# A change to a kernel

A Trainium2 kernel in raw Bass. Each change is traced through the code before it is run; then its result is given, and at the end why.

## The inputs

From the reference program:

~~~python
D_MODEL = 1024
BATCH = 1
SEQ = 512
DEPTH = 1
DEC_BATCH = 8
DEC_SEQ = 4
PAST_LEN = 2048
PAGE_SIZE = 128
HEAD_DIM = 64
N_MLSTM_HEADS = 8
N_NSA_HEADS = 8
N_KV_HEADS = 2
GQ = N_NSA_HEADS // N_KV_HEADS
MLSTM_W = N_MLSTM_HEADS * HEAD_DIM
NSA_W = N_NSA_HEADS * HEAD_DIM
MIX_WIDTH = MLSTM_W + NSA_W
KV_W = N_KV_HEADS * HEAD_DIM
MLSTM_CHUNK = 64
MLSTM_CONV = 4
CMP_BLOCK = 32
SEL_BLOCK = 64
SEL_TOPK = 16
WINDOW = 512
NSA_QBLOCK = 64
N_BUCKETS = 32
MAX_DISTANCE = 128
D_FF = 2688
FFN_CONV = 3
ALPHA = (2.0 * DEPTH) ** 0.25
BETA = (8.0 * DEPTH) ** -0.25
LN_EPS = 1e-5
IN_SIZES = (2 * MLSTM_W, MLSTM_W, MLSTM_W, N_MLSTM_HEADS, N_MLSTM_HEADS,
            NSA_W, KV_W, KV_W, KV_W, KV_W, KV_W, KV_W, 3 * N_NSA_HEADS)
IN_WIDTH = sum(IN_SIZES)
kernel_name = "hymba_mlstm_nsa_convffn_decode_step"
~~~

The reference program's inputs, by name, type and shape:

~~~text
x_prompt: float32 [1, 512, 1024]
x_sample: float32 [8, 4, 1024]
cache_nsa_kv: float32 [160, 128, 4, 2, 64]
cache_win_kv: float32 [8, 512, 2, 2, 64]
state_mlstm_c: float32 [8, 8, 64, 64]
state_mlstm_n: float32 [8, 8, 64]
state_mlstm_m: float32 [8, 8]
state_mlstm_conv: float32 [8, 3, 1024]
state_ffn_conv: float32 [8, 2, 5376]
page_table: int32 [8, 16]
w_in: float32 [1024, 3368]
b_in: float32 [3368]
mlstm_conv_w: float32 [4, 1024]
mlstm_conv_b: float32 [1024]
mlstm_norm_w: float32 [512]
nsa_pool_w: float32 [2, 32, 2]
rel_bias: float32 [32, 8]
w_out: float32 [1024, 1024]
ln1_w: float32 [1024]
ln1_b: float32 [1024]
w_up: float32 [1024, 5376]
b_up: float32 [5376]
ffn_conv_w: float32 [3, 5376]
ffn_conv_b: float32 [5376]
w_down: float32 [2688, 1024]
b_down: float32 [1024]
ln2_w: float32 [1024]
ln2_b: float32 [1024]
~~~

## The kernel

This version passes the check below. Parts that the changes do not touch are left out, as marked.

~~~python
import math
from contextlib import ExitStack
import numpy as np
import concourse.bass as bass
from concourse import mybir
F32 = mybir.dt.float32
F32R = mybir.dt.float32r
I32 = mybir.dt.int32
ALU = mybir.AluOpType
ACT = mybir.ActivationFunctionType
AX = mybir.AxisListType.X
D = 1024
KD = D // 128
T = 512
QT = T // 128
# ... lines 16 to 19 left out
NT = T + NS
HALF = T // 2
H, HD = 8, 64
# ... lines 23 to 36 left out
PAIRS, LAG = QT * 2 * GQ, 2
# ... lines 38 to 49 left out
Z_MQ, Z_MK, Z_MO, Z_MV = 11, 15, 19, 23
# ... lines 51 to 57 left out
COL, NCOL = table(("b_in", ZT), ("mconv_w", 32), ("mconv_b", 8), ("norm_w", 4), ("ln1_w", 8), ("ln1_b", 8),
                  ("b_up", UP), ("fconv_w", 3 * UP), ("fconv_b", UP), ("b_down", 8), ("ln2_w", 8), ("ln2_b", 8))
C128, NC128 = table(("ident", 128), ("causal", 128), ("avg", 128), ("ones", 128), ("hblk", 8), ("onehot", 580),
# ... lines 61 to 68 left out
def constants():
    f = np.float32
    p = np.arange(128)
    c = {"ident": np.eye(128), "causal": np.where(p[None, :] >= p[:, None], 0, NEG), "avg": np.full((128, 128), 1 / D),
# ... lines 73 to 159 left out
def layer(nc, a):
    with ExitStack() as ctx:
# ... lines 162 to 165 left out
        def large(suffix, dt):
            return [(name + suffix, shape, dt) for name, shape in (
# ... lines 168 to 171 left out
                ("mixt", [128, KD, NT]),
# ... lines 173 to 176 left out
        xt, zt, wring, whi_f, mixt, arena = (sb(*t) for t in large("", F32))
# ... lines 178 to 196 left out
        var = sb("var", [128, 32])
        epsc = sb("epsc", [128, 1])
# ... lines 199 to 205 left out
        bank = [q4[i // 2][:, i % 2, :] for i in range(8)]
# ... lines 207 to 212 left out
        def vec(name, i, p0=0, p1=128):
            n = COL[name][0] + i
            return col[p0:p1, n:n + 1]
# ... lines 216 to 218 left out
        ident, causal, avg, ones = k128("ident"), k128("causal"), k128("avg"), k128("ones")
        tv = arena[:, 0:2080].rearrange("p (i h c) -> p i h c", i=QT, h=H)
        tk = arena[:, 2080:4640].rearrange("p (i c) -> p i c", i=QT + 1)
        tkv = arena[:, 4640:7200].rearrange("p (i k c) -> p i k c", i=QT + 1, k=4)
        tb = arena[:, 7200:11296].rearrange("p (h x) -> p h x", h=H)
        flat_mixt = mixt[:, :, :].rearrange("p k c -> p (k c)")
# ... lines 225 to 235 left out
        rows = mixt[0:40, 0:4, :].rearrange("p k c -> p (k c)")[:, 0:2048].rearrange("p (s c) -> p s c", s=2)
        hc = zt[:, Z_MV:Z_MV + 4, :].rearrange("p k c -> p (k c)")[:, 0:2048].rearrange("p (j h d) -> p j h d", j=4, h=H)
# ... lines 238 to 306 left out
        xt_lo, mixt_lo, zt_lo = xt_r, mixt_r, zt_r
        arena_hi = wide(arena_r)
        mix_hi = [arena_r[:, n:n + 4 * NT].rearrange("p (k c) -> p k c", k=4) for n in (0, 4640)]
# ... lines 310 to 319 left out
        x_hi, x_lo, m_hi, m_lo = sem("x_hi"), sem("x_lo"), sem("m_hi"), sem("m_lo")
# ... lines 321 to 334 left out
        ml_st, ml_ce, ml_v, ml_cb, ml_n, ml_wv = (sem(n) for n in ("ml_st", "ml_ce", "ml_v", "ml_cb", "ml_n", "ml_wv"))
        ml_sd, ml_hn, ml_t, ml_mx = (sem(n) for n in ("ml_sd", "ml_hn", "ml_t", "ml_mx"))
# ... lines 337 to 387 left out
        def bc(ap, n):
            return ap.unsqueeze(len(ap.shape)).broadcast_to(list(ap.shape) + [n])
# ... lines 390 to 393 left out
        def high(eng, out, src):
            return eng.activation(out, src, ACT.Copy)
        def low(eng, out, src, hi):
            return eng.tensor_tensor(out, src, hi.bitcast(F32), ALU.subtract)
        def split_hi(act, i):
# ... lines 399 to 402 left out
            high(act, whi[:, i % 2, 0:w], wring[:, i % RING, 0:w]).then_inc(w_hi, 1)
        def split_lo(dve, i):
            dve.wait_ge(w_hi, i + 1)
            w = ITEMS[i][2]
            low(dve, wring_r[:, i % RING, 0:w], wring[:, i % RING, 0:w],
# ... lines 408 to 484 left out
        def _(sp):
# ... lines 486 to 510 left out
            for n in range(ZT):
# ... lines 512 to 518 left out
                if n == Z_MO + 1:
# ... lines 520 to 533 left out
            sp.wait_ge(np_mx, QT)
            sp.dma_start(n0, a["n0"]).then_inc(sd_in, 16)
            sp.wait_ge(ml_ce, QT)
            sp.dma_start(a["out_c_p"], carried[:, QT % 2]).then_inc(st_cp, 16)
            sp.wait_ge(ml_mx, 4)
# ... lines 539 to 568 left out
        def _(pool):
# ... lines 570 to 588 left out
            for s in range(2):
                pool.tensor_copy(by_block(rows[0:8, s]).rearrange("p (q t) c -> p q t c", q=2),
                                 bc(by_head(ident[0:8, 0:8]), 128)).then_inc(ml_rc, 1)
            pool.wait_ge(ml_rc, 2)
            def masked_rows(c):
# ... lines 594 to 596 left out
                pool.tensor_tensor(by_block(rows[32:40, c % 2]).rearrange("p (q t) c -> p q t c", q=2),
                                   gm_neg[:, 128 * c:128 * c + 128].unsqueeze(1).unsqueeze(1).broadcast_to([8, 2, 4, 128]),
                                   bc(by_head(ident[32:40, 32:40]), 128), ALU.mult).then_inc(ml_r, 1)
# ... lines 600 to 607 left out
            pool.wait_ge(tok_k_ev, 2 * (QT + 1))
            pool.wait_ge(stored, 16 * 3)
            for i in range(QT):
                pool.wait_ge(tok_v_ev, i + 1)
                pool.tensor_tensor(wv[:, i, :, :], tv[:, i, :, :], bc(emp[:, 64 + 8 * i:72 + 8 * i], HD + 1),
# ... lines 613 to 620 left out
            for t in range(4):
                c3 = ctv[:, t, :].rearrange("p (b e) -> p b e", b=NB)
                pool.tensor_tensor(c3, c3, bc(scb[:, 8 * t:8 * t + 8], HD), ALU.mult).then_inc(sd_cm, 1)
# ... lines 624 to 632 left out
        def _(act):
            def link(ins):
                step(act, "act", ins)
            act.dma_start(col[:, :], a["cols"]).then_inc(consts, 16)
            def x_high(k):
                act.wait_ge(xin[k // 2], 16)
                high(act, arena_hi[:, k, :], xt[:, k, :]).then_inc(x_hi, 1)
# ... lines 640 to 651 left out
            def conv_rows(m):
# ... lines 653 to 660 left out
                act.activation(u[:, 3:515].rearrange("p (c t) -> p c t", c=2), q4[n % 2][:, :, 0:HALF],
                               ACT.Identity, bias=vec("b_in", n))
                act.activation(us[:, :, 3:7], q4[n % 2][:, 1, HALF:HALF + NS].rearrange("p (b t) -> p b t", b=NB),
                               ACT.Identity, bias=vec("b_in", n)).then_inc(z_act, 1)
            def sigmoid_rows(n):
                if n == Z_G:
                    dst, src, b = gsig[:, :], q4[n % 2][G_N:G_N + 24], vec("b_in", n, G_N, G_N + 24)
                else:
                    dst, src, b = zt[:, n, :], q4[n % 2], vec("b_in", n)
                act.activation(dst[:, 0:T].rearrange("p (c t) -> p c t", c=2), src[:, :, 0:HALF],
                               ACT.Sigmoid, bias=b)
                act.activation(dst[:, T:NT], src[:, 1, HALF:HALF + NS], ACT.Sigmoid, bias=b).then_inc(z_act, 1)
# ... lines 673 to 704 left out
            def window_exp(g):
                act.wait_ge(nw_x, g + 1)
                act.activation(sw, sw, ACT.Exp, bias=st[:, 0:1], accum_out=st[:, 1:2]).then_inc(nw_e, 1)
            def cmp_exp_d(p):
                act.wait_ge(nc_x, p + 1)
                act.activation(pc, pc, ACT.Exp, bias=st[:, 4:5], accum_out=st[:, 5:6]).then_inc(nc_e, 1)
# ... lines 711 to 714 left out
            def selected_exp(p):
                act.wait_ge(ns_x, p + 1)
                act.activation(score[:, p, :], score[:, p, :], ACT.Exp, bias=st[:, 8:9],
# ... lines 718 to 758 left out
            for n in range(ZT):
# ... lines 760 to 768 left out
                if n == Z_G or Z_MO <= n < Z_MO + 4:
# ... lines 770 to 776 left out
                if n == 1:
                    act.wait_ge(g_pre, 1)
                    link(act.activation(lnb[:, :], gf, ACT.Abs))
                    link(act.activation(lnb[:, :], lnb[:, :], ACT.Exp, scale=-1.0))
                    act.activation(lnb[:, :], lnb[:, :], ACT.Ln, bias=1.0).then_inc(g_ln, 1)
# ... lines 782 to 784 left out
                if n == 4:
# ... lines 786 to 788 left out
                    act.activation(emp[:, 0:32], gcol[:, 32:64], ACT.Exp, scale=-1.0)
# ... lines 790 to 792 left out
            def token_columns(i):
                n = 128 if i < QT else NS
                act.wait_ge(tok_t, 3 * i + 2)
                act.activation(tk[0:n, i, :], bank[3][0:n, :], ACT.Copy, scale=QS).then_inc(tok_k_ev, 1)
# ... lines 797 to 802 left out
            def cmp_probs_t(i):
                act.wait_ge(np_ct, i + 1)
                if i >= 1:
                    act.wait_ge(np_o, i)
                act.activation(cpt, bank[7][:, 128:256], ACT.Copy).then_inc(np_cv, 1)
            def probs(m):
                w, slot = 128 * (m // 8) + 128, m % 3
                act.wait_ge(np_x, m + 1)
                for g in range(NG):
                    v = pb[:, slot, g, 0:w]
                    act.activation(v, v, ACT.Exp, bias=mxs[:, 4 + slot, g:g + 1],
                                   accum_out=dens[:, slot, g:g + 1]).then_inc(np_e, 1)
            def probs_t(m):
                w = 128 * (m // 8) + 128
                if m >= 2:
                    act.wait_ge(np_pv, m - 1)
                for g in range(NG):
                    act.wait_ge(np_t, NG * m + g + 1)
                    act.activation(ptb[:, m % 2, g, 0:w], bank[4 + g][:, 0:w], ACT.Copy).then_inc(np_te, 1)
            for m in range(PAIRS + LAG):
                i, c = m // 8, m % 8
                if m < 2:
                    for n in ((0, 1, 2), (3, 4))[m]:
                        token_columns(n)
                if m == 2:
                    act.wait_ge(np_kv, 1)
                    act.activation(kcp, bank[6][:, 0:16], ACT.Copy).then_inc(np_kvs, 1)
                if 2 < m < 4 * QT + 2 and m % 4 == 3:
                    act.wait_ge(ml_x, (m - 3) // 4 + 1)
                    act.activation(wx, wx, ACT.Exp).then_inc(ml_w, 1)
                if m >= LAG:
                    probs_t(m - LAG)
                if m < PAIRS:
                    probs(m)
                if m < PAIRS and c == 5:
# ... lines 838 to 845 stand in the diff
            for i in range(2):
                split_hi(act, I_OUT + i)
            act.wait_ge(sd_x, 1)
            act.activation(gmk, gmk, ACT.Exp)
            act.wait_ge(sd_x, 2)
            act.activation(s32[:, 64:96], s32[:, 32:64], ACT.Exp).then_inc(sd_e, 1)
            act.wait_ge(sd_pe, 5)
            act.activation(at_sb, bank[4][0:32, 0:256], ACT.Copy).then_inc(sd_at, 1)
# ... lines 854 to 861 stand in the diff
                shift = norm_rows[n][0]
                act.activation(shift[:, 0:T].rearrange("p (c t) -> p c t", c=2), q4[2][:, :, 0:HALF], ACT.Copy, scale=float(KD))
                act.activation(shift[:, T:NT], q4[2][:, 1, HALF:HALF + NS], ACT.Copy, scale=float(KD)).then_inc(ln_act, 1)
            def squared(base, m):
                act.wait_ge(ln_d, shifted_rows(base // KD, m))
                if m >= 2:
                    act.wait_ge(ln_a, (KD - 1) * (base // KD) + m - 1)
                act.activation(norm_rows[base // KD][2 if m == 0 else 3], xt[:, m, :], ACT.Square).then_inc(ln_q, 1)
            def raw_high(m):
                act.activation(raw_hi[:, m, 0:NT], xt[:, m, :], ACT.Identity, scale=vec("ln1_w", m)).then_inc(rw_hi, 1)
            def root(n):
                act.wait_ge(ln_dve, 2 * n + 1)
                act.activation(tok5[:, :], tok5[:, :], ACT.Sqrt, bias=epsc[:, :]).then_inc(ln_act, 1)
            for m in range(KD):
                if m == 1:
                    shifted(0)
                    squared(0, 0)
                    raw_high(0)
                    high(act, raw_hi[:, :, NT], col[:, COL["ln1_w"][0]:COL["ln1_w"][0] + KD])
                    high(act, raw_hi[:, :, NT + 1], col[:, COL["ln1_b"][0]:COL["ln1_b"][0] + KD]).then_inc(rw_hi, 1)
                split_hi(act, I_OUT + m + 2)
                if m >= 1:
                    squared(0, m)
                    raw_high(m)
            act.wait_ge(hist, 16)
            act.wait_ge(st_n, 16)
            act.wait_ge(prep, 4)
            def gelu(i):
                act.wait_ge(f_conv, 2 * i + 1)
                t = tf[:, 2 * i % 4, 0:560]
                act.activation(t, t, ACT.Gelu_apprx_tanh).then_inc(f_gelu, 1)
            def gated_hi(i):
                act.wait_ge(f_done, i + 1)
                high(act, f_hi_of(i), zt[:, i, :]).then_inc(f_hi, 1)
            for n in range(UP):
# ... lines 897 to 914 left out
                act.activation(u[:, 2:514], t[:, 0:T], ACT.Identity, bias=b, scale=-1.0)
                act.activation(us[:, :, 2:6], t[:, T:NT].rearrange("p (b t) -> p b t", b=NB), ACT.Identity,
                               bias=b, scale=-1.0).then_inc(f_u, 1)
                act.wait_ge(f_u, n + 1)
                act.activation(tf[:, n % 4, 0:560], u[:, 0:560], ACT.Identity, bias=vec("fconv_b", n),
                               scale=vec("fconv_w", n)).then_inc(f_one, 1)
# ... lines 921 to 941 left out
            act.activation(s4[:, 0:1], epsc[:, :], ACT.Sqrt)
            root(1)
            for m in range(KD):
                act.wait_ge(ln_u, m + 1)
                act.activation(xt[:, m, :], xt[:, m, :], ACT.Identity, bias=vec("ln2_b", m),
                               scale=vec("ln2_w", m)).then_inc(ln_y, 1)
        @block.vector
        def _(dve):
            def link(ins):
                step(dve, "dve", ins)
            def x_low(k):
                dve.wait_ge(x_hi, k + 1)
                low(dve, xt_lo[:, k, :], xt[:, k, :], arena_hi[:, k, :]).then_inc(x_lo, 1)
# ... lines 955 to 960 left out
            dve.memset(epsc[:, :], EPS)
            def rows_conv(m):
# ... lines 963 to 966 left out
                link(dve.tensor_scalar(t, u[:, 0:568], vec("mconv_w", m), vec("mconv_b", m), ALU.mult, ALU.add))
                for j in range(1, 3):
                    link(dve.scalar_tensor_tensor(out=t, in0=u[:, j:568 + j], scalar=vec("mconv_w", 8 * j + m),
# ... lines 970 to 973 left out
                dve.scalar_tensor_tensor(out=t, in0=u[:, 3:571], scalar=vec("mconv_w", 24 + m),
                                         in1=t, op0=ALU.mult, op1=ALU.add).then_inc(conv_done, 1)
            def rows_out(n):
                dve.wait_ge(w_used, n + 1)
                s2 = QS if Z_NQ <= n < Z_NQ + 4 else 1.0
                dve.tensor_scalar(zt[:, n, 0:T].rearrange("p (c t) -> p c t", c=2), q4[n % 2][:, :, 0:HALF],
                                  vec("b_in", n), s2, ALU.add, ALU.mult)
                dve.tensor_scalar(zt[:, n, T:NT], q4[n % 2][:, 1, HALF:HALF + NS], vec("b_in", n), s2,
                                  ALU.add, ALU.mult).then_inc(z_dve, 1)
            def gates_in():
                dve.wait_ge(w_used, Z_G + 1)
                dve.wait_ge(gl_set, 2)
                for dst, p in ((gi, G_I), (gf, G_F)):
                    src, b = q4[Z_G % 2][p:p + 8], vec("b_in", Z_G, p, p + 8)
# ... lines 988 to 999 left out
            def gate_maxima():
# ... lines 1001 to 1003 left out
                dve.tensor_tensor(ga[:, 512:544].rearrange("p (c h) -> p c h", h=H), bc(gm[:, 127:T:128], H),
                                  ident[0:8, 0:8].unsqueeze(1).broadcast_to([8, QT, H]), ALU.mult)
# ... lines 1006 to 1044 left out
            def gate_over_sum(g, k, c):
                link(dve.reciprocal(st[:, c + 2:c + 3], st[:, c + 1:c + 2]))
# ... lines 1047 to 1091 left out
            def select(p):
# ... lines 1093 to 1100 left out
                for u in range(QUADS):
                    s3 = score[:, p, 512 * u:512 * u + 512].rearrange("p (n c) -> p n c", n=8)
                    dve.tensor_tensor_reduce(out=s3, in0=s3, in1=bc(left[:, 8 * u:8 * u + 8], PAST // NBLK), scale=1.0,
# ... lines 1104 to 1173 left out
            def token_columns(i):
                dve.wait_ge(tok_t, 3 * i + 1)
                if i < QT:
# ... lines 1177 to 1179 left out
            def cmp_scores(i):
# ... lines 1181 to 1192 left out
                dve.tensor_tensor(v, v, bc(cmx, n), ALU.subtract).then_inc(np_cx, 1)
            def cmp_probs(i):
# ... lines 1195 to 1198 left out
                link(dve.reciprocal(gsc, den[:, 0:8]))
                link(dve.tensor_tensor(gsc, gsc, gcol[:, 96 + 24 * i:104 + 24 * i], ALU.mult))
                dve.tensor_tensor(v, v, bc(gsc, 4 * i + 4), ALU.mult).then_inc(np_cp, 1)
            def logits(m):
# ... lines 1203 to 1207 left out
                for g in range(NG):
                    ins = dve.tensor_tensor_reduce(out=pb[:, slot, g, 0:w], in0=bank[g][:, 0:w],
                                                   in1=tb[:, GQ * g + j, 384 - 128 * i:512], scale=1.0, scalar=-3e38,
# ... lines 1211 to 1213 left out
            def gated(m):
                i, k, j, slot = m // 8, m // 4 % 2, m % 4, m % 3
                dve.wait_ge(np_e, NG * m + 2)
                link(dve.reciprocal(dens[:, 4 + slot, :], dens[:, slot, :]))
# ... lines 1218 to 1221 left out
            def mixed(i):
                dve.wait_ge(np_pv, 8 * i + 8)
                dve.tensor_copy(mixt[:, 4:8, 128 * i:128 * i + 128],
# ... lines 1225 to 1232 left out
            def carry(c):
# ... lines 1234 to 1239 left out
                link(dve.tensor_tensor(comb, by_token_row(0, 260, 4), bc(by_head(emp[:, 96 + 8 * c:104 + 8 * c]), HD + 1),
                                       ALU.mult))
                link(dve.tensor_tensor(made, kept, bc(rescale[:, 4 * c:4 * c + 4].rearrange("p (b t) -> p b t", b=2), HD + 1),
# ... lines 1243 to 1249 left out
            def divided(c):
# ... lines 1251 to 1260 left out
                link(dve.reciprocal(r, d))
                hv = hc[:, c, :, :].rearrange("p (t q) d -> p q t d", q=2)
                ins = dve.tensor_tensor(hv, num[:, :, :, 0:HD], bc(r, HD), ALU.mult)
# ... lines 1264 to 1268 left out
            def centred_heads(c):
                hv, s8 = hc[:, c, :, :], s4[:, 0:8]
                link(dve.tensor_reduce(s8, hv, AX, ALU.add))
                link(dve.scalar_tensor_tensor(out=hv, in0=bc(s8, HD), scalar=-1.0 / HD, in1=hv,
                                              op0=ALU.mult, op1=ALU.add))
            def head_variance(c):
                link(dve.tensor_tensor(sq, hc[:, c, :, :], hc[:, c, :, :], ALU.mult))
                dve.tensor_reduce(var[:, 8 * c:8 * c + 8], sq, AX, ALU.add).then_inc(ml_n, 1)
            mlstm = (decay, carry, products, divided)
            dve.wait_ge(g_em, 1)
            for q in range(2):
                p = slice(64 * q, 64 * q + 64)
                ins = dve.tensor_copy(rescale[p].rearrange("p (c t) -> p c t", t=4),
                                      emp[p, 128:160].rearrange("p (c t q) -> p q c t", t=4, q=2)[:, q])
            link(ins)
            for g in range(GROUPS):
                dve.tensor_copy(mixt[:, 4:8, T + 16 * g:T + 16 * g + 16], mixd[:, g])
            dve.wait_ge(prep, 3)
            dve.wait_ge(tb_in, 16)
            for m in range(PAIRS + 2):
                i, c = m // 8, m % 8
                if c == 3 and i >= 1:
                    mixed(i - 1)
                if m < PAIRS:
                    logits(m)
                if 1 <= m <= PAIRS:
                    gated(m - 1)
                if m < 2:
                    for n in ((0, 1, 2), (3, 4))[m]:
                        token_columns(n)
                if m == 2:
                    dve.wait_ge(np_kv, 1)
                    dve.tensor_tensor(vblk, bank[7][:, 0:HD].unsqueeze(1).broadcast_to([128, H, HD]),
                                      bc(k128("hblk"), HD), ALU.mult).then_inc(np_kvs, 1)
                if m < PAIRS and c == 4:
                    cmp_scores(i)
                if m < PAIRS and c == 6:
                    cmp_probs(i)
                if 2 <= m < 4 * QT + 2:
                    mlstm[(m - 2) % 4]((m - 2) // 4)
                if 6 <= m < 4 * QT + 6 and m % 4 == 2:
# ... lines 1310 to 1325 stand in the diff
                .then_inc(sd_qm, 1)
            F_, G_, M_, MT, X1, X3, X4, XN, WI, WKE, SCE, EM, DN, QN, T1, VS = (s(c) for c in range(16))
            dve.wait_ge(sd_pe, 1)
            link(dve.tensor_copy(F_, bank[7][0:32, 0:8]))
            link(dve.tensor_tensor(G_, gcol[0:32, 72:80], F_, ALU.subtract))
            g3 = gd.rearrange("p (h s) -> p h s", h=H)
            w3 = gmk.rearrange("p (h s) -> p h s", h=H)
            dve.tensor_tensor(g3, bc(G_, 32), ident[0:32, 0:32].unsqueeze(1).broadcast_to([32, 8, 32]),
                              ALU.mult).then_inc(sd_dve, 1)
            dve.wait_ge(sd_pe, 2)
            link(dve.tensor_tensor(w3, bank[7][0:32, 64:320].rearrange("p (h s) -> p h s", h=H),
                                   k32("maskb").unsqueeze(1).broadcast_to([32, 8, 32]), ALU.add))
            link(dve.tensor_reduce(M_, w3, AX, ALU.max))
            dve.tensor_tensor(M_, M_, m0, ALU.max).then_inc(sd_dve, 1)
            dve.wait_ge(sd_dve, 2)
            dve.tensor_tensor(w3, w3, bc(M_, 32), ALU.subtract).then_inc(sd_x, 1)
            link(dve.tensor_tensor(MT, F_, M_, ALU.add))
            dve.tensor_tensor(X1, m0, M_, ALU.subtract)
            dve.tensor_scalar(XN, MT, -1.0, None, ALU.mult)
            dve.wait_ge(sd_pe, 4)
            dve.tensor_tensor(X3, G_, bank[7][0:32, 8:16], ALU.subtract)
            dve.tensor_tensor(X4, m0, bank[7][0:32, 8:16], ALU.subtract).then_inc(sd_x, 1)
            dve.wait_ge(sd_e, 1)
            dve.wait_ge(sd_pe, 3)
            dve.scalar_tensor_tensor(out=aa, in0=bank[5][0:32, 0:256], scalar=QS, in1=gmk,
                                     op0=ALU.mult, op1=ALU.mult).then_inc(sd_dve, 1)
            dve.tensor_tensor(gd[:, 0:64].rearrange("p (h b) -> p h b", h=H), bc(SCE, NB),
                              k32("selb").unsqueeze(1).broadcast_to([32, H, NB]), ALU.mult)
            dve.tensor_tensor(wvs.rearrange("p (h d) -> p h d", h=H), tvs.rearrange("p (h d) -> p h d", h=H),
                              bc(WKE, HD), ALU.mult)
            dve.tensor_tensor(wks.rearrange("p (h d) -> p h d", h=H), tk[0:32, QT, :].rearrange("p (h d) -> p h d", h=H),
                              bc(WKE, HD), ALU.mult).then_inc(sd_dve, 1)
            dve.wait_ge(sd_dve, 4)
            def expand(h):
                if h >= 4:
                    dve.wait_ge(sd_u, h - 3)
                dve.tensor_tensor(vexp[:, h % 4, :].rearrange("p (b e) -> p b e", b=NB),
                                  wvs[:, HD * h:HD * h + HD].unsqueeze(1).broadcast_to([32, NB, HD]),
                                  bc(k32("bm"), HD), ALU.mult).then_inc(sd_vx, 1)
            dve.tensor_reduce(DN, aa.rearrange("p (h s) -> p h s", h=H), AX, ALU.add)
            q8 = tmp[:, 0, :].rearrange("p (h b) -> p h b", h=H)
            link(dve.tensor_tensor(q8, bank[5][0:32, 256:320].rearrange("p (h b) -> p h b", h=H),
                                   k32("bm").unsqueeze(1).broadcast_to([32, 8, 8]), ALU.mult))
            link(dve.tensor_reduce(QN, q8, AX, ALU.add))
# ... lines 1370 to 1378 stand in the diff
                split_lo(dve, I_OUT + i)
            for c in range(2):
                dve.wait_ge(sd_int, c + 1)
                out = inter.rearrange("p (t c) d -> p c t d", c=2)[:, c]
                wi = WI.rearrange("p (t c) -> p c t", c=2)[:, c]
                dve.tensor_tensor(out, bank[2 + c][0:32, 0:256].rearrange("p (t d) -> p t d", t=4), bc(wi, HD),
                                  ALU.mult).then_inc(sd_iv, 1)
            dve.wait_ge(sd_iv, 2)
            dve.wait_ge(sd_pe, 6)
            link(dve.tensor_tensor(hcs, inter, bank[6][0:32, :].rearrange("p (h d) -> p h d", h=H), ALU.add))
            dve.wait_ge(sd_dve, 5)
            link(dve.tensor_scalar(T1, DN, -1.0, None, ALU.mult))
            link(dve.tensor_tensor(T1, T1, DN, ALU.max))
            link(dve.tensor_tensor(T1, T1, EM, ALU.max))
            link(dve.reciprocal(T1, T1))
            link(dve.tensor_tensor(hcs, hcs, bc(T1, HD), ALU.mult))
            link(dve.tensor_reduce(T1, hcs, AX, ALU.add))
            link(dve.scalar_tensor_tensor(out=hcs, in0=bc(T1, HD), scalar=-1.0 / HD, in1=hcs,
                                          op0=ALU.mult, op1=ALU.add))
            link(dve.tensor_tensor(sqs, hcs, hcs, ALU.mult))
            dve.tensor_reduce(VS, sqs, AX, ALU.add).then_inc(sd_hn, 1)
            dve.wait_ge(sd_pe, 7)
            for c in range(2):
                p = slice(64 * c, 64 * c + 64)
                dve.tensor_copy(scb[p].rearrange("p (t b) -> p t b", t=4),
                                bank[7][p, 320:384].rearrange("p (t c b) -> p c t b", t=4, c=2)[:, c]).then_inc(sd_sc, 1)
            link(dve.tensor_copy(sc8[:, :], bank[7][0:8, 384:392]))
            dve.wait_ge(sd_at, 2)
            link(dve.reciprocal(VS, VS))
            dve.tensor_tensor(hcs, hcs, bc(VS, HD), ALU.mult).then_inc(sd_hn, 1)
            dve.wait_ge(sd_pe, 9)
            for t in range(4):
                last = dve.scalar_tensor_tensor(out=mixt[:, t, T:NT], in0=bank[4][:, 32 * t:32 * t + 32],
# ... lines 1412 to 1419 stand in the diff
            n3 = n0.rearrange("p (h d) -> p h d", h=H)
            link(dve.tensor_tensor(n3, n3, bc(sc8[:, :], HD), ALU.mult))
            dve.wait_ge(sd_pe, 8)
            dve.tensor_tensor(n3, n3, bank[5][0:8, :].rearrange("p (h d) -> p h d", h=H), ALU.add).then_inc(sd_end, 1)
            def state_added(t):
                dve.wait_ge(sd_cm, t + 1)
                dve.wait_ge(sd_u, 2 * t + 2)
                dve.tensor_tensor(ctv[:, t, :], ctv[:, t, :], bank[6 + t % 2], ALU.add).then_inc(sd_cn, 1)
            def residual(base, m):
                t = xt[:, m, :]
                if base == 0:
                    if m == 0:
                        dve.wait_ge(xin2, 16 * KD)
                    else:
                        link(dve.scalar_tensor_tensor(out=t, in0=t, scalar=ALPHA, in1=norm_rows[0][0], op0=ALU.mult,
                                                      op1=ALU.subtract))
                else:
                    link(dve.tensor_tensor(t, raw_lo[:, m, 0:NT].bitcast(F32), raw_hi[:, m, 0:NT].bitcast(F32), ALU.add))
                    link(dve.tensor_tensor(t, t, rstd, ALU.mult))
                    link(dve.scalar_tensor_tensor(out=t, in0=mean, scalar=vec("ln1_w", m), in1=t, op0=ALU.mult,
                                                  op1=ALU.subtract))
                    link(dve.tensor_scalar(t, t, -ALPHA, var[:, m:m + 1], ALU.mult, ALU.add))
                    if m >= 1:
                        link(dve.tensor_tensor(t, t, norm_rows[1][0], ALU.subtract))
            def added(base, m):
                dve.wait_ge(w_used, I_OUT + m + 1 if base == 0 else I_DOWN + DOWN_PARTS * (m + 1))
                t = xt[:, m, :]
                t2, p = t[:, 0:T].rearrange("p (c t) -> p c t", c=2), q4[m % 2]
                if base == 0 and m == 0:
                    dve.scalar_tensor_tensor(out=t2, in0=t2, scalar=ALPHA, in1=p[:, :, 0:HALF], op0=ALU.mult, op1=ALU.add)
                    dve.scalar_tensor_tensor(out=t[:, T:NT], in0=t[:, T:NT], scalar=ALPHA, in1=p[:, 1, HALF:HALF + NS],
                                             op0=ALU.mult, op1=ALU.add).then_inc(ln_d, 1)
                else:
                    dve.tensor_tensor(t2, t2, p[:, :, 0:HALF], ALU.add)
                    dve.tensor_tensor(t[:, T:NT], t[:, T:NT], p[:, 1, HALF:HALF + NS], ALU.add).then_inc(ln_d, 1)
# ... lines 1455 to 1468 left out
            def raw_low(m):
                dve.wait_ge(rw_hi, m + 1 if m == 0 else m + 2)
                dve.scalar_tensor_tensor(out=raw_lo[:, m, 0:NT], in0=xt[:, m, :], scalar=vec("ln1_w", m),
                                         in1=raw_hi[:, m, 0:NT].bitcast(F32), op0=ALU.mult,
                                         op1=ALU.subtract).then_inc(rw_lo, 1)
            def variance(n):
                dve.wait_ge(ln_pe, pe_stat(n, "tokens"))
                link(dve.tensor_copy(var[:, 8:13], bank[6][:, 0:5]))
                link(dve.tensor_tensor(var[:, 8:13], var[:, 8:13], var[:, 8:13], ALU.mult))
                dve.tensor_tensor(tok5[:, :], bank[7][:, 0:5], var[:, 8:13], ALU.subtract).then_inc(ln_dve, 1)
            def inverse(n):
                dve.wait_ge(ln_act, act_stat(n, "root"))
                link(dve.reciprocal(tok5[:, :], tok5[:, :]))
                dg = scaled[0]
                dve.tensor_tensor(by_block(dg[:, 0:T]), ident.unsqueeze(1).broadcast_to([128, 4, 128]),
                                  bc(tok5[:, 0:4], 128), ALU.mult)
                dve.tensor_tensor(dg[:, T:NT], ident[:, 128 - NS:128], tok5[:, 4:5].broadcast_to([128, NS]),
                                  ALU.mult).then_inc(ln_dve, 1)
            for m in range(KD):
                if m == 1:
# ... lines 1489 to 1491 left out
                    for c, name in ((NT, "ln1_w"), (NT + 1, "ln1_b")):
                        low(dve, raw_lo[:, :, c], col[:, COL[name][0]:COL[name][0] + KD], raw_hi[:, :, c])
# ... lines 1494 to 1508 left out
            def gated_lo(i):
                dve.wait_ge(f_hi, i + 1)
                low(dve, zt_lo[:, i, :], zt[:, i, :], f_hi_of(i)).then_inc(f_lo, 1)
# ... lines 1512 to 1519 left out
            def scaled_rows(n):
# ... lines 1521 to 1527 left out
                dve.tensor_scalar(rowsum[:, n % 2:n % 2 + 1], p[:, 1, HALF + NS + 1:HALF + NS + 2], vec("b_up", n), None,
# ... lines 1529 to 1535 left out
            def convolved(n):
                dve.wait_ge(f_one, n + 1)
                u, t = uf[:, n % 4, :], tf[:, n % 4, 0:560]
                link(dve.scalar_tensor_tensor(out=t, in0=u[:, 1:561], scalar=vec("fconv_w", UP + n),
                                              in1=t, op0=ALU.mult, op1=ALU.add))
                dve.scalar_tensor_tensor(out=t, in0=u[:, 2:562], scalar=vec("fconv_w", 2 * UP + n),
# ... lines 1542 to 1557 left out
            dve.tensor_scalar(var[:, 0:8], col[:, COL["ln1_b"][0]:COL["ln1_b"][0] + KD], ALPHA, None, ALU.mult)
            link(dve.tensor_tensor(mean, mean, rstd, ALU.mult))
            link(dve.tensor_tensor(var[:, 0:8], var[:, 0:8], col[:, COL["b_down"][0]:COL["b_down"][0] + KD], ALU.add))
# ... lines 1561 to 1595 left out
        def _(pe):
# ... lines 1597 to 1639 left out
            def window_keys(g, i):
                t = bundle("keys", g, i)
                for w in range(2):
                    chunk = on_chip(g, i, w)
                    for k in range(2):
                        mm = pe.transpose(t[:, 256 * w + 128 * k:256 * w + 128 * k + 128], chunk[:, 128 * k:128 * k + 128],
                                          ident)
                mm.then_inc(nd_t, 1)
            def page_keys(g, i):
                t = bundle("keys", g, i)
                for k in range(4):
                    mm = pe.transpose(t[:, 128 * k:128 * k + 128], on_chip(g, i, k)[:, 256:384], ident)
# ... lines 1652 to 1678 left out
            def new_values():
                pe.wait_ge(z_dve, Z_WV)
                t = bundle("new_values")
                pe.transpose(t[0:32, 0:128], zt[:, Z_SV, T:NT], ident)
                pe.transpose(t[0:32, 128:256], zt[:, Z_WV, T:NT], ident).then_inc(nd_t, 1)
            def cmp_keys_t(p):
                t = bundle("cmp_keys", p)
                pe.wait_ge(nd_ce, p + 1)
                for s in range(SG):
                    mm = pe.transpose(t[:, 128 * s:128 * s + 128], craw[:, s].rearrange("p e c -> p (e c)"), ident)
# ... lines 1689 to 1696 left out
            def window_t(g, new):
                pe.wait_ge(nw_p, g + 1)
                t = bundle("window", g, new)
                if new:
                    mm = pe.transpose(t[0:32, 0:128], sw[:, 512:544], ident)
                else:
                    for k in range(4):
                        mm = pe.transpose(t[:, 128 * k:128 * k + 128], sw[:, 128 * k:128 * k + 128], ident)
# ... lines 1705 to 1720 left out
            def importance_t(p):
# ... lines 1722 to 1725 left out
                pe.transpose(t[:, 128:256], pext, ident).then_inc(nd_t, 1)
# ... lines 1727 to 1730 left out
            def selected_t(p, k):
                pe.wait_ge(ns_p, 5 * p + k + 1)
                t = bundle("selected", p, k)
                if k < 4:
                    for c in range(4):
                        mm = pe.transpose(t[:, 128 * c:128 * c + 128], score[:, p, 512 * k + 128 * c:512 * k + 128 * c + 128],
                                          ident)
                else:
                    mm = pe.transpose(t[0:32, 0:128], score[:, p, PAST:SCW], ident)
# ... lines 1740 to 1752 left out
            def output_t(p):
                pe.wait_ge(nd_oc, p + 1)
                pe.transpose(bank[7][:, 128:256], osb, ident).then_inc(nd_o, 1)
# ... lines 1756 to 1807 left out
            for n in range(ZT):
# ... lines 1809 to 1819 left out
                def gates_turned():
                    pe.wait_ge(rel_sb, 1)
                    pe.wait_ge(g_rdy, 1)
                    for i in range(QT):
                        pe.transpose(b6[:, 8 * i:8 * i + 8], gi[:, 128 * i:128 * i + 128], ident[0:8, 0:8])
                        pe.transpose(b6[:, 32 + 8 * i:40 + 8 * i], lnb[:, 128 * i:128 * i + 128], ident[0:8, 0:8])
                        pe.transpose(b6[:, 248 + 8 * i:256 + 8 * i], gm[:, 128 * i:128 * i + 128], ident[0:8, 0:8])
                    pe.matmul(b6[:, 216:248], ones[0:8, :], ga[:, 512:544], start=True, stop=True)
                    pe.transpose(b6[0:32, 72:80], gi[:, T:NT], ident[0:8, 0:8])
                    pe.transpose(b6[0:32, 80:88], gf[:, T:NT], ident[0:8, 0:8])
                    pe.wait_ge(z_act, 1)
                    for i in range(QT + 1):
                        c = 128 if i < QT else NS
                        mm = pe.transpose(b6[0:c, 96 + 24 * i:120 + 24 * i], gsig[:, 128 * i:128 * i + c], ident[0:24, 0:24])
# ... lines 1834 to 1851 left out
            def token_columns(i):
                n = 128 if i < QT else NS
                for b, tiles, free, at in ((2, range(Z_MV, Z_MV + 4), tok_v_ev, i),
# ... lines 1855 to 1858 left out
                    for c, t in enumerate(tiles):
                        mm = pe.transpose(bank[b][0:n, 128 * c:128 * c + 128], zt[:, t, 128 * i:128 * i + n], ident)
                    mm.then_inc(tok_t, 1)
            def cmp_keys_and_values():
                pe.wait_ge(tok_v_ev, QT + 1)
                pe.wait_ge(tok_k_ev, 2 * QT + 2)
                pe.wait_ge(g_col, 1)
                for i in range(QT):
                    for g in range(NG):
                        p = slice(64 * g, 64 * g + 64)
                        pe.matmul(b6[p, 4 * i:4 * i + 4], tkv[:, i, 0, p], wkey[:, g, :], start=True, stop=True)
                        mm = pe.matmul(b7[p, 0:HD], wrep[:, g, 16 - 4 * i:80 - 4 * i], tkv[:, i, 1, p], start=(i == 0), stop=(i == QT - 1))
# ... lines 1871 to 1884 left out
            def cmp_transposed(i):
                pe.wait_ge(np_cp, i + 1)
                pe.transpose(b7[:, 128:256], scp.rearrange("p h c -> p (h c)"), ident).then_inc(np_ct, 1)
# ... lines 1888 to 1906 left out
            def transposed(m):
                for g in range(NG):
# ... lines 1909 to 1911 left out
                    for kk in range(m // 8 + 1):
                        mm = pe.transpose(bank[4 + g][:, 128 * kk:128 * kk + 128],
                                          pb[:, m % 3, g, 128 * kk:128 * kk + 128], ident)
# ... lines 1915 to 1930 left out
            def exponents(c):
# ... lines 1932 to 1934 left out
                else:
                    pe.wait_ge(tok_v_ev, QT + 1)
                    pe.wait_ge(tok_k_ev, 2 * QT + 2)
                for q in range(2):
                    mm = pe.matmul(bank[2 + q], gl[:, token_rows(c)], rows[:, c % 2, 512 * q:512 * q + 512],
                                   start=True, stop=True)
                mm.then_inc(ml_d, 1)
            def states(c):
                pe.wait_ge(ml_x, c + 1)
                pe.wait_ge(ml_wv, c + 1)
                for t in range(4):
                    for q in range(2):
                        h, at = 2 * t + q, 260 + 65 * (t % 2)
                        mm = pe.matmul(bank[2 + t // 2][64 * q:64 * q + 64, at:at + 65], tk[:, c, HD * h:HD * h + HD],
                                       wv[:, c, h, :], start=True, stop=True)
                if c >= 1:
                    pe.wait_ge(ml_ce, c)
                    for t in range(4):
                        for q in range(2):
                            p = slice(64 * q, 64 * q + 64)
                            mm = pe.matmul(bank[2 + q][:, 65 * t:65 * t + 65], zt[p, Z_MQ + t, token_rows(c)],
                                           carried[p, c % 2, t, :], start=True, stop=True)
                mm.then_inc(ml_st, 1)
            def scores(c):
                pe.wait_ge(ml_ce, c + 1)
                for t in range(4):
                    for q in range(2):
                        p = slice(64 * q, 64 * q + 64)
                        mm = pe.matmul(bank[2 + q][:, 128 * t:128 * t + 128], zt[p, Z_MK + t, token_rows(c)],
                                       zt[p, Z_MQ + t, token_rows(c)], start=True, stop=True)
                mm.then_inc(ml_s, 1)
            def values(c):
                pe.wait_ge(ml_a, c + 1)
                for t in range(4):
                    for q in range(2):
# ... lines 1970 to 1975 stand in the diff
                if m < PAIRS:
                    scores_n(m)
                if m == 0:
                    for n in range(3):
                        token_columns(n)
                if m == 1:
                    for n in range(3, QT + 1):
                        token_columns(n)
# ... lines 1984 to 1989 stand in the diff
                    values_n(m - LAG - 1)
                if LAG <= m < PAIRS + LAG:
                    transposed(m - LAG)
                if m < PAIRS and c == 3:
                    cmp_scores(i)
# ... lines 1995 to 2008 stand in the diff
            pe.wait_ge(sd_dve, 1)
            pe.matmul(b7[0:32, 64:320], ones[0:32, 0:32], gd, start=True, stop=True).then_inc(sd_pe, 1)
            pe.wait_ge(ml_n, QT)
            pe.wait_ge(sd_in, 48)
            for h in (0, 2, 4, 6, 1, 3, 5, 7):
                if h == 1:
                    step(pe, "pe", mm)
                q = zt[half(h), Z_MQ + h // 2, T:NT]
                pe.matmul(b5[0:32, 32 * h:32 * h + 32], q, zt[half(h), Z_MK + h // 2, T:NT], start=True, stop=True)
                mm = pe.matmul(b5[0:32, 256 + 8 * h:264 + 8 * h], q, ntv[half(h), h // 2, :], start=True, stop=True)
            mm.then_inc(sd_pe, 1)
            pe.wait_ge(sd_dve, 2)
            pe.matmul(b7[0:32, 8:16], k32("selend"), s32[:, 16:24], start=True, stop=True).then_inc(sd_pe, 1)
            pe.wait_ge(sd_dve, 3)
            for h in range(H):
                mm = pe.transpose(b4[0:32, 32 * h:32 * h + 32], aa[:, 32 * h:32 * h + 32], ident[0:32, 0:32])
            mm.then_inc(sd_pe, 1)
            pe.wait_ge(sd_qm, 1)
            for t in range(4):
                for b in range(NB):
                    for c in range(2):
                        mm = pe.matmul(bank[2 + c][0:32, HD * t:HD * t + HD],
                                       qm[half(c), t].rearrange("p b x -> p (b x)")[:, 32 * b:32 * b + 32],
                                       ctv[half(c), t, HD * b:HD * b + HD], start=(t == 0 and b == 0),
                                       stop=(b == NB - 1), skip_group_check=True)
                        if t == 3 and b == NB - 1:
                            mm.then_inc(sd_int, 1)
            pe.wait_ge(sd_at, 1)
            for h in range(H):
                mm = pe.matmul(b6[0:32, HD * h:HD * h + HD], at_sb[:, 32 * h:32 * h + 32],
                               tvs[:, HD * h:HD * h + HD], start=True, stop=True)
            mm.then_inc(sd_pe, 1)
            pe.wait_ge(sd_dve, 4)
            pe.matmul(b7[:, 320:384], ones[0:32, :], gd[:, 0:64], start=True, stop=True)
# ... lines 2043 to 2045 left out
            def state_update(h):
# ... lines 2047 to 2050 left out
                pe.matmul(bank[6 + t % 2][half(h), :], tk[0:32, QT, HD * h:HD * h + HD], vexp[:, h % 4, :],
                          start=True, stop=True).then_inc(sd_u, 1)
            def decode_rows():
                pe.wait_ge(sd_hn, 2)
                for t in range(4):
                    mm = pe.transpose(b4[:, 32 * t:32 * t + 32], hcs[:, 2 * t:2 * t + 2, :].rearrange("p h d -> p (h d)"),
                                      ident[0:32, 0:32])
# ... lines 2058 to 2078 left out
            def out_tile(m):
# ... lines 2080 to 2085 left out
                project(q4[m % 2], I_OUT + m, 1, lambda n: mix_hi[1 - n // 4][:, n % 4, :], lambda n: mixt_lo[:, (n + 4) % KD, :], KD, m_lo if m == 0 else None,
# ... lines 2087 to 2099 left out
            pe.wait_ge(ml_mx, 4)
# ... lines 2101 to 2227 left out
~~~

## The check

Each version is built for the chip and then run in the instruction-level simulator with its race detector on. The run must end, and the outputs must be finite and agree with the reference within bounds. A version can fail by a data race, a semaphore race, a deadlock, NaN or inf, wrong values, a read of memory that it has not written, or a refusal by the build. The simulator fills memory that was never written with NaN and refuses most reads of bytes that still belong to an earlier tile.

## Change 1, to the kernel above

~~~diff
--- before.py
+++ after.py
@@ -838,8 +838,12 @@
                     cmp_exp(i)
                 if m >= 8 and c == 0:
                     cmp_probs_t(i - 1)
-            act.wait_ge(ml_n, QT)
-            act.activation(var[:, :], var[:, :], ACT.Sqrt, bias=epsc[:, :], scale=1.0 / HD).then_inc(ml_sd, 1)
+                if m == 4 * QT + 4:
+                    act.wait_ge(ml_n, QT)
+                    act.activation(var[:, :], var[:, :], ACT.Sqrt, bias=epsc[:, :], scale=1.0 / HD).then_inc(ml_sd, 1)
+                if 0 <= m - 27 < 4:
+                    act.wait_ge(ml_mx, m - 26)
+                    high(act, mix_hi[0][:, m - 27, 0:T], mixt[:, m - 27, 0:T]).then_inc(m_hi, 1)
             act.wait_ge(np_mx, QT)
             for k in range(4):
                 high(act, mix_hi[1][:, k, :], mixt[:, 4 + k, :]).then_inc(m_hi, 1)
@@ -854,8 +858,7 @@
             act.wait_ge(sd_hn, 1)
             act.activation(s32[:, 120:128], s32[:, 120:128], ACT.Sqrt, bias=epsc[0:32, :], scale=1.0 / HD).then_inc(sd_at, 1)
             act.wait_ge(sd_end, 1)
-            for k in range(4):
-                high(act, mix_hi[0][:, k, :], mixt[:, k, :]).then_inc(m_hi, 1)
+            high(act, mix_hi[0][:, :, T:NT], mixt[:, 0:4, T:NT]).then_inc(m_hi, 1)
             def shifted(n):
                 act.wait_ge(ln_pe, pe_stat(n, "first"))
                 act.wait_ge(stored, 16 * 4)
@@ -1310,16 +1313,22 @@
                     centred_heads((m - 6) // 4)
                 if 6 <= m < 4 * QT + 6 and m % 4 == 3:
                     head_variance((m - 7) // 4)
+                c = m - 22
+                if c == 0:
+                    dve.wait_ge(ml_sd, 1)
+                    link(dve.reciprocal(var[:, :], var[:, :]))
+                if 0 <= c < QT:
+                    dve.tensor_tensor(hc[:, c, :, :], hc[:, c, :, :], bc(var[:, 8 * c:8 * c + 8], HD),
+                                      ALU.mult).then_inc(ml_hn, 1)
+                t = m - 27
+                if 0 <= t < 4:
+                    dve.wait_ge(ml_t, t + 1)
+                    dve.scalar_tensor_tensor(out=mixt[:, t, 0:T], in0=bank[2 + t % 2], scalar=vec("norm_w", t),
+                                             in1=zt[:, Z_MO + t, 0:T], op0=ALU.mult, op1=ALU.mult).then_inc(ml_mx, 1)
+            for n in range(4):
+                dve.wait_ge(m_hi, n + 1)
+                low(dve, mixt_lo[:, n, 0:T], mixt[:, n, 0:T], mix_hi[0][:, n, 0:T])
             mixed(QT - 1)
-            dve.wait_ge(ml_sd, 1)
-            link(dve.reciprocal(var[:, :], var[:, :]))
-            dve.tensor_tensor(hc[:, :, :, :].rearrange("p j h d -> p (j h) d"),
-                              hc[:, :, :, :].rearrange("p j h d -> p (j h) d"), bc(var[:, :], HD),
-                              ALU.mult).then_inc(ml_hn, 1)
-            for t in range(4):
-                dve.wait_ge(ml_t, t + 1)
-                dve.scalar_tensor_tensor(out=mixt[:, t, 0:T], in0=bank[t % 2], scalar=vec("norm_w", t),
-                                         in1=zt[:, Z_MO + t, 0:T], op0=ALU.mult, op1=ALU.mult).then_inc(ml_mx, 1)
             s = lambda c: s32[:, 8 * c:8 * c + 8]
             dve.wait_ge(sd_qz, 1)
             dve.tensor_copy(qm[:, :, :, 0:TS], zt[:, Z_MQ:Z_MQ + 4, T:NT].rearrange("p t (b q) -> p t b q", b=NB)) \
@@ -1370,9 +1379,8 @@
             link(dve.tensor_tensor(QN, QN, WI, ALU.mult))
             dve.tensor_tensor(DN, DN, QN, ALU.add).then_inc(sd_dve, 1)
             def mixed_low(n):
-                dve.wait_ge(m_hi, n + 1)
-                h, k = (1, n) if n < 4 else (0, n - 4)
-                low(dve, mixt_lo[:, 4 * h + k, :], mixt[:, 4 * h + k, :], mix_hi[h][:, k, :]).then_inc(m_lo, 1)
+                dve.wait_ge(m_hi, 4 + n + 1)
+                low(dve, mixt_lo[:, 4 + n, :], mixt[:, 4 + n, :], mix_hi[1][:, n, :]).then_inc(m_lo, 1)
             for n in range(4):
                 mixed_low(n)
             for i in range(2):
@@ -1412,8 +1420,8 @@
                                                 scalar=vec("norm_w", t), in1=zt[:, Z_MO + t, T:NT],
                                                 op0=ALU.mult, op1=ALU.mult)
             last.then_inc(sd_end, 1)
-            for n in range(4, KD):
-                mixed_low(n)
+            dve.wait_ge(m_hi, KD + 1)
+            low(dve, mixt_lo[:, 0:4, T:NT], mixt[:, 0:4, T:NT], mix_hi[0][:, :, T:NT]).then_inc(m_lo, 4)
             for h in range(4):
                 expand(h)
             dve.wait_ge(sd_in, 48)
@@ -1970,6 +1978,14 @@
                         mm = pe.matmul(bank[2 + q][:, 65 * t:65 * t + 65], wx[:, 512 * q + 128 * t:512 * q + 128 * t + 128],
                                        tv[:, c, 2 * t + q, :], start=True, stop=True)
                 mm.then_inc(ml_v, 1)
+            def turned_heads(t):
+                pe.wait_ge(ml_hn, QT)
+                if t >= 2:
+                    pe.wait_ge(ml_mx, t - 1)
+                for j in range(QT):
+                    mm = pe.transpose(bank[2 + t % 2][:, 128 * j:128 * j + 128],
+                                      hc[:, j, 2 * t:2 * t + 2, :].rearrange("p h d -> p (h d)"), ident)
+                mm.then_inc(ml_t, 1)
             mlstm = (exponents, states, scores, values)
             for m in range(PAIRS + LAG + 1):
                 i, c = m // 8, m % 8
@@ -1984,6 +2000,8 @@
                     cmp_keys_and_values()
                 if 2 <= m < 4 * QT + 2:
                     mlstm[(m - 2) % 4]((m - 2) // 4)
+                if 26 <= m < 30:
+                    turned_heads(m - 26)
                 if m >= 8 and c == 2:
                     cmp_values(i - 1)
                 if m >= LAG + 1:
@@ -1995,14 +2013,6 @@
                 if m < PAIRS and c == 7:
                     cmp_transposed(i)
             pe.wait_ge(np_mx, QT)
-            pe.wait_ge(ml_hn, 1)
-            for t in range(4):
-                if t >= 2:
-                    pe.wait_ge(ml_mx, t - 1)
-                for j in range(QT):
-                    mm = pe.transpose(bank[t % 2][:, 128 * j:128 * j + 128],
-                                      hc[:, j, 2 * t:2 * t + 2, :].rearrange("p h d -> p (h d)"), ident)
-                mm.then_inc(ml_t, 1)
             b7, b5, b4 = bank[7], bank[5], bank[4]
             half = lambda h: slice(64 * (h % 2), 64 * (h % 2) + 64)
             pe.matmul(b7[0:32, 0:8], k32("trib"), gcol[0:32, 80:88], start=True, stop=True).then_inc(sd_pe, 1)
~~~

### Trace

1. The hunks in diff order.
 - Act, loop: the `var` Sqrt moves to m == 20. At m = 27..30, `high` copies `mixt[:, m-27, 0:T]` to `mix_hi[0]`, incrementing `m_hi`.
 - Act, tail: four whole-tile copies become one [128, 4, 32] copy of columns T:NT.
 - DVE, loop: reciprocal of `var` at m = 22, `hc` scaling at 22..25 (`ml_hn` four times), `mixt` rows at 27..30 from `bank[2 + t % 2]`. Four `low` calls follow the loop.
 - DVE, tail: `mixed_low` handles only tiles 4..7 and waits for `m_hi` 5..8. One final `low` waits for 9 and adds 4 to `m_lo`.
 - PE: `turned_heads` runs at m = 26..29 in banks 2 and 3. The old block after `np_mx` on banks 0 and 1 goes.

2. Constants: QT = 4, GQ = 4, so PAIRS = 32 and LAG = 2. Act and DVE run m = 0..33; PE runs 0..34. All new trips (20, 22..25, 26..29, 27..30) fall inside. The DVE body reassigns `c` and `t` only at its end, and `i, c = m // 8, m % 8` restores `c` on the next trip.

3. Statistics. `head_variance` runs at m = 7, 11, 15, 19, giving `ml_n` = 4 at DVE trip 19. Act waits for that at 20, after `probs(20)`. Could DVE trip 19 need a later Act trip? `gated(18)` needs `np_e` from `probs(18)`, and the last `divided(3)` is at 17, fed by `values(3)` at PE 17. No later Act trip is required. DVE 22 waits for `ml_sd` 1, and its reciprocal is linked before the scaling reads `var`. The Trainium skill warns that DVE's drain does not make a same-engine read-after-write safe; the link is what covers it.

4. `hc`. Slice 3 is written at 17, centred at 18 with `link`, squared at 19 with `link`, and scaled at 25. Each scaling reads 8 columns of `var` and a [128,8,64] slice, matching `bc(var[:, 8 * c:8 * c + 8], HD)`. PE waits `pe.wait_ge(ml_hn, QT)`, so all four are complete before transpose 0.

5. Interlock at trips 26..30.
 - PE 26: needs DVE 25. Its `values_n(23)` comes after `turned_heads(0)`; DVE 27's `mixed(2)` needs `np_pv` 24 from it, while DVE 25 does not.
 - DVE 27: `ml_t` 1 comes from PE 26. Act 27: `ml_mx` 1 comes from DVE 27, whose `gated(26)` needs only Act 26.
 - PE 28: `turned_heads(2)` waits for `ml_mx` 1, from DVE 27. PE 29 waits for `ml_mx` 2, from DVE 28, which needs `ml_t` 2 from PE 27 and `scores_n(28)`, placed before the new call at PE 28.
 - Act 28: `ml_mx` 2 from DVE 28. `cmp_exp(3)` at Act 29 is needed by DVE 30's `cmp_probs(3)`; Act 29 waits for nothing of DVE later than DVE 29.
 - Act 30 waits for `ml_mx` 4 from DVE 30, which needs `ml_t` 4 from PE 29 and `scores_n(30)` from PE 30. PE 30 can follow PE 29; Act 30's `probs(30)` precedes its new wait.
 - Every edge goes to the same or an earlier point. No cycle is found in the printed lines.

6. Banks 2 and 3. Their mLSTM uses end with `values(3)` at PE 17 and DVE's read in `divided(3)`, ordered before `ml_hn`. Could attention use them at 26..30? `logits` reads `bank[g]` (0, 1), probability transposes use `bank[4 + g]`, and compressed data is in 6 and 7 where printed. The outputs of `scores_n`, `values_n` and `cmp_scores` are partly left out. For t = 2 the bank-2 overwrite waits for `ml_mx` 1, for t = 3 bank 3 waits for 2; adjacent t use different banks, as the Trainium skill's PSUM page requires when two engines are active.

7. Do later decode matmuls overwrite banks 2 and 3 too early? PE waits for `sd_qm`, issued after DVE waited for `m_hi` 4. Act gave `m_hi` 4 only after `ml_mx` 4. The reads have completed.

8. `mix_hi[0]` is arena columns 0:2176, now written at Act 27 instead of after `sd_end`. It covers all of `tv` (0:2080) and `tk[:, 0, 0:96]`. Readers: Pool's `wv` multiply, ordered by `ml_wv` into `states`; `values(3)` at PE 17, ordered by `ml_v`; `states(0)` at PE 3. Decode reads `tk[0:32, QT, :]`, which starts at 2080 + 2048 = 4128, beyond 2176. `tkv` begins at 4640 and `tb` at 7200, also clear. Any scratch placed there by left-out lines cannot be judged.

9. `mixt[:, 0:4, 0:T]` is now written while attention runs. `rows` occupies its first 2048 flat columns on 40 partitions, last read by `exponents(3)` at PE 14, long before `ml_hn`. `mixed(i)` writes only tiles 4..7. Other names on `flat_mixt` are left out; no printed attention operand is shown there.

10. `m_hi` count: Act gives 4 in the loop, 4 for `mix_hi[1]`, then 1, total 9 = KD + 1. DVE waits 1..4, 5..8, 9, all in that order by one producer. DVE's four loop-tail `low` calls subtract in place only after Act's matching `high` has completed. Act's copy of `mixt[:, 0:4, T:NT]` waits for `sd_end` 1, set by the last decode row. Columns 0:T and T:NT are each split exactly once.

11. `m_lo`: 4 from `mixed_low`, then +4, total 8 as before. `out_tile` consumes tiles 4..7 first (`mixt_lo[:, (n + 4) % KD, :]`), then 0..3, so values 1..4 cover tiles 4..7 and 8 covers the rest. The four `low` calls without increment precede several linked and signalled DVE instructions; the Trainium skill gives DVE a strict FIFO queue. Is an increment of 4 legal? The Trainium skill's overview lists compute semaphores as incrementing by 1, which leaves a doubt about the builder. No printed line settles a refusal, and the arithmetic is sound if it is accepted.

12. Other users of altered semaphores. SP waits for `np_mx` QT before `ml_mx` 4, so its later loads do not start earlier than attention's end. PE's `ml_mx` 4 wait before projection still holds. Pool's lines around `sd_qz` are left out; a wait there on `ml_mx` alone would now open earlier, but none is printed.

13. Removed PE waits: `np_mx` QT stays before the decode matmuls on banks 4, 5 and 7. Banks 0 and 1 are no longer used between the loop and projection, which removes a hazard. New operands are fp32 transposes into fp32 PSUM and DVE instructions with one PSUM input each, both allowed.

14. Weighing: no certain fault emerges. The riskiest new access is Act's early write of `mix_hi[0]` over `tv`, closed by `act.wait_ge(ml_mx, m - 26)` through `ml_hn` and the finished `divided(3)`. Remaining doubt lies in hidden aliases of `mixt` or arena and in the increment of 4. The forecast is that the version passes.

Verdict before the run: it passes the check (chance of passing: 72 in 100).

### Result

The version passed the check. It also gave the right result on a Trainium2 chip.

## Why change 1 passed

A near version deadlocked:

~~~text
DeadlockException: Deadlock detected!
simulate(): machine quiescent with 44 timeline(s) still parked — deadlock:
  core 0 I-11621: parked on SemWait { wait: SyncWait { sync_type: semaphore, id: 184, ant_name: Some("np_x"), wait_mode: sem_ge_imm, wait_value: Some(24), wait_reg: None }, receive_overhead_ns: 29 }
  core 0 I-2205: parked on SemWait { wait: SyncWait { sync_type: semaphore, id: 196, ant_name: Some("np_mx"), wait_mode: sem_ge_imm, wait_value: Some(4), wait_reg: None }, receive_overhead_ns: 0 }
[cut]
~~~

From that version to this one:

~~~diff
--- before.py
+++ after.py
@@ -839,6 +839,10 @@
                 if m >= 8 and c == 0:
                     cmp_probs_t(i - 1)
-            act.wait_ge(ml_n, QT)
-            act.activation(var[:, :], var[:, :], ACT.Sqrt, bias=epsc[:, :], scale=1.0 / HD).then_inc(ml_sd, 1)
+                if m == 4 * QT + 4:
+                    act.wait_ge(ml_n, QT)
+                    act.activation(var[:, :], var[:, :], ACT.Sqrt, bias=epsc[:, :], scale=1.0 / HD).then_inc(ml_sd, 1)
+                if 0 <= m - 27 < 4:
+                    act.wait_ge(ml_mx, m - 26)
+                    high(act, mix_hi[0][:, m - 27, 0:T], mixt[:, m - 27, 0:T]).then_inc(m_hi, 1)
             act.wait_ge(np_mx, QT)
             for k in range(4):
~~~

Change 1 puts a wait for Act inside the DVE attention loop: at m = 22, `dve.wait_ge(ml_sd, 1)`. The loops feed each other, because Act's `probs(m)` waits for `np_x` m + 1 and that comes from DVE's logits. So `ml_sd` must be given by an Act trip that needs nothing DVE issues after this wait.

`if m == 4 * QT + 4:` does this. Act takes the Sqrt at trip 20, after `probs(20)`. Its `act.wait_ge(ml_n, QT)` is met by `head_variance(3)` at DVE trip 19.

The near version kept the Sqrt after Act's loop. DVE has passed `logits(22)` when it stops at trip 22, so `np_x` ends at 23. Act needs 24 for `probs(23)`, and the message shows a timeline parked on `np_x` 24. The wait on `np_mx` 4 is likely a consequence, since `mixed(3)` is never reached.

The near version also lacked the four in-loop `m_hi` copies, but DVE never reached the code that needs them. That shortage was not run separately.

The later handshake closes too: `ml_hn` 4 at DVE 25, `turned_heads(0)` at PE 26, `ml_mx` 1 at DVE 27, then Act 27. The rule is read from the code: a wait's producer must not depend on work queued behind it.

The trace in hindsight. The forecast was right. Step 3 decided it, placing the Sqrt at Act 20 between DVE 19 and DVE 22; step 5 closed the later handshake. Step 14 ranks the arena write as riskiest, though the near run failed at the wait of step 3.

Step 8 is false in "now written at Act 27 instead of after `sd_end`": Act 27 writes only columns 0:512, trips 27..30 write 0:T of each tile, and T:NT still follows `sd_end`.

Step 13 is false in "DVE instructions with one PSUM input each": the `hc` scaling and the `low` calls have none.

Step 11's doubt over `.then_inc(m_lo, 4)` is settled for this build, simulator and chip run. Its FIFO remark serves here: the later `m_lo` increment sits on a DVE compute instruction behind the four `low` calls, so it covers them. Steps 6, 8, 9 and 12 left unseen aliases or lines open; no failure showed there.

To carry over. When a wait moves from after a loop into a loop that exchanges work with another engine, find the trip on which its producer signals, and check that the producer can reach it without anything the waiting engine issues later.
